# A change to a kernel

A Trainium2 kernel in raw Bass. Each change is traced through the code before it is run; then its result is given, and at the end why.

## The inputs

From the reference program:

~~~python
D_MODEL = 1024
BATCH = 1
SEQ = 512
DEPTH = 1
DEC_BATCH = 8
DEC_SEQ = 1
PAST_LEN = 4096
PAGE_SIZE = 128
D_RNN = D_MODEL
RG_BLOCKS = 16
RG_BW = D_RNN // RG_BLOCKS
CONV_W = 4
RG_C = 8.0
GLA_HEADS = 4
GLA_DK = D_MODEL // 2
GLA_DV = D_MODEL
GLA_DKH = GLA_DK // GLA_HEADS
GLA_DVH = GLA_DV // GLA_HEADS
GLA_RANK = 16
GLA_TAU = 16.0
GLA_CHUNK = 64
N_GROUPS = 4
EXP_PER_GROUP = 8
N_EXPERTS = N_GROUPS * EXP_PER_GROUP
D_EXPERT = 512
TOP_K = 2
MOE_BLOCK = 128
ALPHA = (2.0 * DEPTH) ** 0.25
BETA = (8.0 * DEPTH) ** -0.25
LN_EPS = 1e-5
RMS_EPS = 1e-6
N_IN = 2 * D_RNN + 2 * GLA_DK + 2 * GLA_DV + GLA_RANK + 2 * D_MODEL
kernel_name = 'hawk_gla_hiermoe_deepnorm_adaln_step'
F32 = jnp.float32
~~~

The reference program's inputs, by name, type and shape:

~~~text
x_prompt: float32 [1, 512, 1024]
x_sample: float32 [8, 1, 1024]
state_conv: float32 [1, 8, 3, 1024]
state_rglru: float32 [1, 8, 1024]
state_gla: float32 [1, 8, 4, 128, 256]
c_prompt: float32 [1, 1024]
c_sample: float32 [8, 1024]
w_mod: float32 [1, 1024, 6144]
b_mod: float32 [1, 6144]
w_in: float32 [1, 1024, 7184]
b_in: float32 [1, 7184]
conv_w: float32 [1, 4, 1024]
conv_b: float32 [1, 1024]
rg_wa: float32 [1, 16, 64, 64]
rg_ba: float32 [1, 1024]
rg_wx: float32 [1, 16, 64, 64]
rg_bx: float32 [1, 1024]
rg_lambda: float32 [1, 1024]
gla_wa2: float32 [1, 16, 512]
gla_ba: float32 [1, 512]
gla_norm_g: float32 [1, 256]
p_a: float32 [1, 1024, 1024]
p_b: float32 [1, 1024, 1024]
w_o: float32 [1, 1024, 1024]
ln1_g: float32 [1, 1024]
ln1_b: float32 [1, 1024]
w_grp: float32 [1, 1024, 4]
b_grp: float32 [1, 4]
w_exp: float32 [1, 1024, 32]
b_exp: float32 [1, 32]
we_gate: float32 [1, 32, 1024, 512]
we_up: float32 [1, 32, 1024, 512]
we_down: float32 [1, 32, 512, 1024]
ln2_g: float32 [1, 1024]
ln2_b: float32 [1, 1024]
~~~

## The kernel

This version passes the check below. Parts that the changes do not touch are left out, as marked.

~~~python
from contextlib import ExitStack
import concourse.bass as bass
from concourse import mybir
F32 = mybir.dt.float32
I32 = mybir.dt.int32
ACT = mybir.ActivationFunctionType
ALU = mybir.AluOpType
AX = mybir.AxisListType.X
P = 128
D = 1024
KD = D // P
T = 512
NS = 8
NT = T + NS
HALF = NT // 2
TILES = 5
CONV = 4
HEADS = 4
DKH = 128
DVH = 256
CH = 64
NCH = T // CH
RANK = 16
TAU = 16.0
NG = 4
EPG = 8
NE = NG * EPG
DE = 512
CAP = 64
PAIRS = 2 * NT
NBLK = 48
TW = NBLK + 2
SPLITS = 9
OOB = 1 << 20
ALPHA = 2.0 ** 0.25
LN_EPS = 1e-5
RMS_EPS = 1e-6
BIG = 1e30
WT = KD * 512
R_C = 0
R_CONVST = 9
R_H0 = 33
R_CONVW = 41
R_CONVB = 45
R_BA = 46
R_BX = 47
R_LAM = 48
R_BIN = 49
R_MISC = 56
ROWS = 57
# ... lines 51 to 78 left out
JOBS = plan_jobs()
INDEX = {job: n for n, job in enumerate(JOBS)}
WTILES = ([("w_mod", m * 512) for m in range(12)]
# ... lines 82 to 85 left out
MOD_TILES = 12
def ring_slot(t):
    return t % 3 if t < MOD_TILES else t % 2
def ring_plan():
    last, turns, plan = {}, {}, []
    for t in range(len(WTILES)):
        s = ring_slot(t)
        turns[s] = turns.get(s, 0) + 1
        plan.append((s, last.get(s), turns[s]))
        last[s] = t
    return plan
RING = ring_plan()
def build(nc, t, outs):
    (y_prompt, y_sample, new_conv_p, new_rg_p, new_gla_p, new_conv_s, new_rg_s, new_gla_s) = outs
    hf_dram = nc.dram_tensor("hf_scratch", (NT, D), F32, kind="Internal").ap()
    table_dram = nc.dram_tensor("table_scratch", (CAP * TW, 2), I32, kind="Internal").ap()
    pair_dram = nc.dram_tensor("pair_scratch", (PAIRS, D), F32, kind="Internal").ap()
    with ExitStack() as ctx:
        sem_names = {}
        def sem(name):
            sem_names[name] = ctx.enter_context(nc.semaphore(name))
            return sem_names[name]
        MEM = 53100
        mem = ctx.enter_context(nc.sbuf_tensor("mem", [P, MEM], F32))
        ps = ctx.enter_context(nc.psum_tensor("ps", [P, 8, 512], F32))
        def area(at, *shape):
            n = 1
            for s in shape:
                n *= s
            v = mem[:, at:at + n]
            if len(shape) == 2:
                v = v.rearrange("p (a b) -> p a b", b=shape[1])
            if len(shape) == 3:
                v = v.rearrange("p (a b c) -> p a b c", b=shape[1], c=shape[2])
            return v
        ring = [area(s * WT, KD, 512) for s in range(6)]
        B = 3 * WT
        hT = area(B, KD, NT)
        O = area(B + 4160, KD, NT)
        TB = B + 8320
# ... lines 126 to 132 left out
        A = area(A0, KD, NT)
        Q = area(A0 + 4160, KD, NT)
        Z0 = A0 + 8320
        Z = area(Z0, KD, NT)
        L = area(Z0, HEADS, NT)
        K2 = area(Z0 + 2080, HEADS, NT)
        EX = area(TB, HEADS, NT)
# ... lines 140 to 144 left out
        S = [area(Z0, HEADS, DVH), area(Z0 + 1040, HEADS, DVH)]
# ... lines 146 to 156 left out
        xT = [area(Z0 + 512 * j, KD, CAP) for j in range(2)]
        sg = [area(Z0 + 1024 + 512 * j, DE) for j in range(2)]
        act = [area(Z0 + 2048 + 512 * j, DE) for j in range(2)]
        acT = [area(Z0 + 3072 + 256 * j, 4, CAP) for j in range(2)]
# ... lines 161 to 165 left out
        small = [Z0 + 4160]
        def keep(*shape):
            n = 1
            for s in shape:
                n *= s
            v = area(small[0], *shape)
            small[0] += n
            assert small[0] <= MEM, small[0]
            return v
        ident = keep(P)
        ones = keep(P)
# ... lines 177 to 180 left out
        cs = keep(KD, 9)
        modT = keep(16, 9)
        alpha_w = keep(KD, RANK)
        route_w = keep(KD, NG + NE)
        route_b = keep(NG + NE)
        lam = keep(6, 8)
        rl = keep(KD, 11)
        hl = keep(KD, 9)
        tmp8 = keep(4, 8)
        qs = keep(HEADS, NS)
        ela = keep(HEADS, NS)
        dec = keep(HEADS, NCH)
        bt = keep(HEADS, NCH)
        stats = keep(2, 6)
        mv = keep(4)
        wpair = keep(TILES, 2)
        wa2 = area(2 * WT + 2048, 512)
        al = area(2 * WT + 2560, NT)
        scan_mask = area(2 * WT + 3080, NT)
        v_samp = area(2 * WT, D)
        v_samp = keep(D)
        rt = [TB]
        def rtmp(*shape):
            n = 1
            for s in shape:
                n *= s
            v = area(rt[0], *shape)
            rt[0] += n
            assert rt[0] <= TB + 3968
            return v
        LG = rtmp(TILES, NG + NE)
        j4 = rtmp(NG)
        j32 = rtmp(NE)
        m64 = rtmp(SPLITS)
        g_eq = rtmp(TILES, NG)
        g_e = rtmp(TILES, NG)
        g_m = rtmp(12, TILES)
        ml = rtmp(TILES, NE)
        e_eq = rtmp(TILES, NE)
        OH = rtmp(TILES, 2, NE)
        M = rtmp(TILES, NE)
        rank = rtmp(TILES, NE)
        cnt = rtmp(4, NE)
        many = rtmp(NE, SPLITS)
        prod = rtmp(TILES, 2, NE)
        r1 = rtmp(TILES, 2)
        b1 = rtmp(TILES, 2)
        q1 = rtmp(TILES, 2)
        ge = rtmp(TILES * 2, SPLITS - 1)
        blk_f = rtmp(NBLK)
        iota_i = rtmp(64)
        addr_f = rtmp(TILES, 2)
        addr_i = keep(TILES, 2).bitcast(I32)
        payload = keep(TILES, 2, 2).bitcast(I32)
        blk_i = keep(NBLK + 1).bitcast(I32)
        idx = area(Z0 + 3584, TW, 2).bitcast(I32)
        gidx = [area(Z0 + 3700 + j, 1).bitcast(I32) for j in range(2)]
        sidx = [area(Z0 + 3702 + j, 1).bitcast(I32) for j in range(2)]
        oobt = area(2 * WT, TW * 2).bitcast(I32)
        outrow = area(2 * WT + 1024, 2, D)
        job_done = sem("job_done")
        slot_free = [sem(f"slot_free{s}") for s in range(3)]
# ... lines 243 to 254 left out
        dve_step = sem("dve_step")
# ... lines 256 to 310 left out
        m_ready = sem("m_ready")
        iotas = sem("iotas")
        addr_ready = sem("addr_ready")
        table_clear = sem("table_clear")
        oob_ready = sem("oob_ready")
        table_filled = sem("table_filled")
        blocks_ready = sem("blocks_ready")
        pair = lambda name: [sem(f"{name}{j}") for j in range(2)]
        we_in = [sem(f"we_in{s}") for s in range(6)]
        xg_clear = sem("xg_clear")
        idx_copied = sem("idx_copied")
        xg_in = pair("xg_in")
        moved = pair("moved")
        xt_done = pair("xt_done")
        xT_ready = pair("xT_ready")
        gu_done = pair("gu_done")
        sg_ready = pair("sg_ready")
        act_ready = pair("act_ready")
        tr_done = pair("tr_done")
        acT_ready = pair("acT_ready")
        dn_done = pair("dn_done")
        y_ready = pair("y_ready")
        started = sem("started")
        scattered = sem("scattered")
        pe_turns = sem("pe_turns")
        pool_turns = sem("pool_turns")
        ln2_in = sem("ln2_in")
        yp_in = [sem(f"yp_in{i}") for i in range(TILES)]
        yw_ready = sem("yw_ready")
        fin_q = sem("fin_q")
        fin_a = sem("fin_a")
        norm_ready = sem("norm_ready")
        y_out_ready = sem("y_out_ready")
        out_sem = sem("out_sem")
        STARTS_AT_ONE = [s for l in (xt_done, xT_ready, gu_done, act_ready, tr_done, acT_ready, dn_done, y_ready)
                         for s in l]
        def rows(i):
            return P if i < 4 else NS
        def slot_banks(job):
            s = 2 * (INDEX[job] % 3)
            return ps[:, s:s + 2, :]
        def two_halves(job):
            return slot_banks(job)[:, :, 0:HALF]
        def halves(v):
            return v.rearrange("p (h n) -> p h n", h=2)
        def await_job(eng, job):
            eng.wait_ge(job_done, INDEX[job] + 1)
        def freed(job):
            return slot_free[INDEX[job] % 3]
        block = ctx.enter_context(nc.Block())
        @block.sync
        def _(sp):
            sp.dma_start(x_tok[0:NS, 4, :], t["x_sample"].rearrange("b o d -> (b o) d")).then_inc(x_in, 16)
            sp.dma_start(x_tok[:, 0:4, :], t["x_prompt"][0].rearrange("(i p) d -> p i d", p=P)).then_inc(x_in, 16)
            def load_tile(n):
                name, col = WTILES[n]
                s, before, _ = RING[n]
                if before is not None:
                    sp.wait_ge(w_used, before + 1)
                sp.dma_start(ring[s], t[name][0][:, col:col + 512].rearrange("(k p) n -> p k n", p=P))\
                  .then_inc(w_in_slot[s], 16)
            for n in range(MOD_TILES + 8):
                load_tile(n)
            def load_state(b):
                if b >= 2:
                    sp.wait_ge(st_out[b % 2], 16 * (b // 2))
                    sp.wait_ge(job_done, INDEX[("os", b - 2)] + 1)
                else:
                    sp.wait_ge(job_done, INDEX[("kt", 3)] + 1)
                    sp.wait_ge(kt_ready, 1)
                sp.dma_start(st[b % 2], t["state_gla"][0, b].rearrange("h k v -> k h v")).then_inc(st_in[b % 2], 16)
# ... lines 382 to 396 left out
            sp.wait_ge(outs_ready, 2)
            sp.dma_start(new_rg_p[0], outrow[0:1, 1, :]).then_inc(out_sem, 16)
            sp.dma_start(new_rg_s[0], outrow[1:9, 1, :]).then_inc(out_sem, 16)
            for i in range(TILES):
                sp.wait_ge(hf_ready, i + 1)
                sp.dma_start(hf_dram[i * P:i * P + rows(i), :], hf[i % 2][0:rows(i), :]).then_inc(hf_out[i % 2], 16)
            sp.wait_ge(blocks_ready, 1)
            sp.wait_ge(started, 1)
            n = sp.value_load(blk_i[0:1, NBLK:NBLK + 1], min_val=0, max_val=NBLK)
            sp.wait_ge(out_sem, 16 * 4)
            with sp.Fori(0, NBLK // 2) as i:
                for j in range(2):
                    with sp.If(n > i * 2 + j):
                        e = sp.value_load(blk_i[0:1, bass.ds(i * 2 + j, 1)], min_val=0, max_val=NE - 1)
                        sp.wait_ge(gu_done[j], i + 1)
                        for s, w in ((0, "we_gate"), (1, "we_up")):
                            sp.dma_start(ring[3 * j + s], t[w][0, bass.ds(e, 1)].rearrange("o (p k) n -> p (o k) n", p=P))\
                              .then_inc(we_in[3 * j + s], 16)
                        sp.wait_ge(dn_done[j], i + 1)
                        if j == 1:
                            sp.wait_ge(addr_ready, 1)
                        sp.dma_start(ring[3 * j + 2].rearrange("p k n -> p (k n)"),
                                     t["we_down"][0, bass.ds(e, 1)].rearrange("o (p k) n -> p (o k n)", p=P))\
                          .then_inc(we_in[3 * j + 2], 16)
            sp.wait_ge(scattered, 1)
            for i in range(TILES):
                r = rows(i)
                sp.dma_start(yp[i][0:r], pair_dram[2 * P * i:2 * P * i + 2 * r, :].rearrange("(p k) d -> p k d", k=2))\
                  .then_inc(yp_in[i], 16)
            for v, name in enumerate(("ln2_g", "ln2_b")):
                sp.dma_start(ln2[:, v, :], t[name][0:1, :].to_broadcast([P, D])).then_inc(ln2_in, 16)
            for i in range(TILES):
                sp.wait_ge(y_out_ready, i + 1)
                r = rows(i)
                dst = y_prompt[0][i * P:i * P + r, :] if i < 4 else y_sample.rearrange("b o d -> (b o) d")
                sp.dma_start(dst, ft[i][0:r, :]).then_inc(out_sem, 16)
            sp.wait_ge(out_sem, 16 * (4 + TILES))
# ... lines 434 to 437 left out
        def _(pool):
            steps = [0]
            def link(ins):
                steps[0] += 1
                ins.then_inc(pool_step, 1)
                pool.wait_ge(pool_step, steps[0])
            link(pool.memset(packrows[0:ROWS, :], 0.0))
            pool.sem_inc(rows_clear, 1)
            link(pool.memset(ident[:], 0.0))
            link(pool.memset(ones[:], 1.0))
            link(pool.memset(maskT[:], 1.0))
            link(pool.affine_select(out=ident[:], in_=ident[:], compare_op=ALU.not_equal, fill=1.0, base=0,
                               pattern=[[-1, P]], channel_multiplier=1))
            link(pool.affine_select(out=upper[:], in_=ones[:], compare_op=ALU.is_ge, fill=0.0, base=-1,
                               pattern=[[1, P]], channel_multiplier=-1))
            link(pool.affine_select(out=sel8[0:9, :], in_=ones[0:9, :], compare_op=ALU.is_ge, fill=0.0, base=-8,
                               pattern=[[0, P]], channel_multiplier=1))
            for q in range(2):
# ... lines 456 to 471 left out
            pool.wait_ge(o_done, NCH)
            pool.iota(oobt[0:CAP, :], pattern=[[0, TW * 2]], base=OOB, channel_multiplier=0).then_inc(oob_ready, 1)
            pool.wait_ge(oob_ready, 1)
            pool.dma_start(table_dram.rearrange("(p b) c -> p (b c)", p=CAP), oobt[0:CAP, :]).then_inc(table_clear, 16)
            pool.wait_ge(yb_ready, KD)
            ii = iota_i.bitcast(I32)
            link(pool.iota(ii[:, 0:NG], pattern=[[1, NG]], base=-99, channel_multiplier=0))
            link(pool.tensor_copy(j4[:], ii[:, 0:NG]))
            link(pool.iota(ii[:, 0:NE], pattern=[[1, NE]], base=-99, channel_multiplier=0))
            link(pool.tensor_copy(j32[:], ii[:, 0:NE]))
            link(pool.iota(ii[:, 0:SPLITS], pattern=[[CAP, SPLITS]], base=0, channel_multiplier=0))
            link(pool.tensor_copy(m64[:], ii[:, 0:SPLITS]))
            link(pool.iota(ii[:, 0:NBLK], pattern=[[1, NBLK]], base=0, channel_multiplier=0))
            link(pool.tensor_copy(blk_f[:], ii[:, 0:NBLK]))
            for k in range(2):
                link(pool.iota(payload[:, :, k, 0], pattern=[[P, TILES]], base=0, channel_multiplier=1))
                link(pool.iota(payload[:, :, k, 1], pattern=[[2 * P, TILES]], base=k, channel_multiplier=2))
            link(pool.memset(LG[:, 4, :], 0.0))
            pool.sem_inc(iotas, 1)
            for s in STARTS_AT_ONE:
                pool.sem_inc(s, 1)
            pool.sem_inc(started, 1)
            pool.wait_ge(addr_ready, 1)
            pool.wait_ge(table_clear, 16)
            for i in range(TILES):
                for k in range(2):
                    pool.indirect_dma_start(
                        table_dram, bass.IndirectOffsetOnAxis(ap=addr_i[0:rows(i), i, k:k + 1], axis=0),
                        payload[0:rows(i), i, k, :], None).then_inc(table_filled, 16)
            for j in range(2):
                link(pool.memset(xg[j][0:CAP, :], 0.0))
            pool.wait_ge(table_filled, 16 * 2 * TILES)
            tv = table_dram.rearrange("(p b) c -> p b c", p=CAP)
            for j in range(2):
                h = TW // 2
                pool.dma_start(idx[0:CAP, j * h:j * h + h, :], tv[:, j * h:j * h + h, :]).then_inc(moved[j], 16)
            pool.wait_ge(moved[0], 16)
            pool.wait_ge(moved[1], 16)
            for j in range(2):
                pool.wait_ge(hf_out[j], 16 * (3 - j))
            def gather(j):
                pool.sem_inc(pool_turns, 1)
                pool.indirect_dma_start(xg[j][0:CAP, :], None, hf_dram,
                                        bass.IndirectOffsetOnAxis(ap=gidx[j][0:CAP, 0:1], axis=0),
                                        bounds_check=NT - 1, oob_is_err=False).then_inc(xg_in[j], 16)
            for j in range(2):
                pool.tensor_copy(gidx[j][0:CAP, :], idx[0:CAP, j, 0:1]).then_inc(idx_copied, 1)
                pool.wait_ge(idx_copied, j + 1)
                gather(j)
            pool.wait_ge(blocks_ready, 1)
            n = pool.value_load(blk_i[0:1, NBLK:NBLK + 1], min_val=0, max_val=NBLK)
            with pool.Fori(0, NBLK // 2) as i:
                for j in range(2):
                    with pool.If(n > i * 2 + j):
                        pool.wait_ge(xt_done[j], i + 2)
                        pool.tensor_copy(gidx[j][0:CAP, :], idx[0:CAP, bass.ds(i * 2 + (j + 2), 1), 0:1]
                                         .rearrange("p o c -> p (o c)")).then_inc(idx_copied, 1)
                        pool.wait_ge(idx_copied, i * 4 + (2 * j + 3))
                        gather(j)
                        pool.wait_ge(moved[j], i * 16 + 16)
                        pool.tensor_copy(sidx[j][0:CAP, :], idx[0:CAP, bass.ds(i * 2 + j, 1), 1:2]
                                         .rearrange("p o c -> p (o c)")).then_inc(idx_copied, 1)
                        pool.wait_ge(idx_copied, i * 4 + (2 * j + 4))
                        pool.wait_ge(y_ready[j], i * 2 + 3)
                        pool.sem_inc(pool_turns, 1)
                        pool.indirect_dma_start(
                            pair_dram, bass.IndirectOffsetOnAxis(ap=sidx[j][0:CAP, 0:1], axis=0),
                            yb[j][0:CAP, :], None, bounds_check=PAIRS - 1, oob_is_err=False).then_inc(moved[j], 16)
            with pool.Fori(0, NBLK // 2) as i:
                for j in range(2):
                    with pool.If(n > i * 2 + j):
                        pool.wait_ge(moved[j], i * 16 + 32)
                        pool.sem_inc(pool_turns, 1)
            pool.sem_inc(scattered, 1)
        @block.scalar
        def _(sc):
            steps = [0]
            def link(ins):
                steps[0] += 1
                ins.then_inc(act_step, 1)
                sc.wait_ge(act_step, steps[0])
# ... lines 553 to 562 left out
            for c0, m, src in ((0, 512, t["gla_ba"]), (512, 256, t["gla_norm_g"]), (768, RANK, b_in[:, 5120:5136])):
                sc.dma_start(packrows[R_MISC:R_MISC + 1, c0:c0 + m], src).then_inc(pack_in, 16)
            sc.dma_start(mod_sb[0:9, :], t["b_mod"][0:1, :].to_broadcast([9, 6 * D])).then_inc(bmod_in, 16)
            sc.dma_start(alpha_w[:], t["w_in"][0][:, 5120:5136].rearrange("(k p) n -> p k n", p=P)).then_inc(small_in, 16)
            sc.dma_start(route_w[:, :, 0:NG], t["w_grp"][0].rearrange("(k p) n -> p k n", p=P)).then_inc(small_in, 16)
            sc.dma_start(route_w[:, :, NG:NG + NE], t["w_exp"][0].rearrange("(k p) n -> p k n", p=P)).then_inc(small_in, 16)
            sc.dma_start(route_b[:, 0:NG], t["b_grp"][0:1, :].to_broadcast([P, NG])).then_inc(small_in, 16)
            sc.dma_start(route_b[:, NG:NG + NE], t["b_exp"][0:1, :].to_broadcast([P, NE])).then_inc(small_in, 16)
            sc.dma_start(new_conv_s[0, :, 0:2, :], t["state_conv"][0][:, 1:3, :]).then_inc(s_out, 16)
            await_job(sc, ("pack", 0))
# ... lines 573 to 594 left out
            def evacuate(job, out, func, bias, ready, half_view=True):
                await_job(sc, job)
                src = two_halves(job)
                sc.activation(halves(out), src, func, bias=bias).then_inc(freed(job), 1)
                return ready
            def sqrt_step(c):
                sc.wait_ge(th_ready, c + 1)
                sc.activation(rg["sq"][c % 2], rg["th"][c % 2], ACT.Sqrt).then_inc(sqrt_ready, 1)
# ... lines 603 to 674 left out
            def square(h):
                if h >= 2:
                    await_job(sc, ("ss", h - 2))
                sc.activation(sq[h % 2], O[:, 2 * h:2 * h + 2, :], ACT.Square).then_inc(sq_ready, 1)
            def root(h):
                sc.wait_ge(var_ready, h + 1)
                sc.activation(rms[h % 2], rms[h % 2], ACT.Sqrt).then_inc(rms_ready, 1)
            def gate(c):
                await_job(sc, ("gg", c))
                if c >= 2:
                    sc.wait_ge(yb_ready, c - 1)
                link(sc.activation(halves(gt[c % 2]), two_halves(("gg", c)), ACT.Silu,
                                   bias=fp[:, c, R_BIN + 4:R_BIN + 5]))
                sc.sem_inc(freed(("gg", c)), 1)
                sc.sem_inc(gt_ready, 1)
# ... lines 690 to 723 left out
            for v, name in enumerate(("ln1_g", "ln1_b")):
                sc.dma_start(lnp[:, v, :], t[name][0:1, :].to_broadcast([P, D])).then_inc(lnp_in, 16)
            for i in range(TILES):
                for k in range(2):
# ... lines 728 to 738 left out
            sc.wait_ge(ge_q, 2)
            sc.activation(g_m[:, 6, :], g_m[:, 5, :], ACT.Exp).then_inc(ge_a, 1)
            sc.wait_ge(blocks_ready, 1)
            sc.wait_ge(started, 1)
            sc.wait_ge(xt_done[0], 2)
            sc.activation(xT[0], ps[:, 0, :].rearrange("p (k n) -> p k n", k=KD), ACT.Copy).then_inc(xT_ready[0], 1)
            n = sc.value_load(blk_i[0:1, NBLK:NBLK + 1], min_val=0, max_val=NBLK)
            with sc.Fori(0, NBLK // 2) as i:
                for j in range(2):
                    with sc.If(n > i * 2 + j):
                        sc.wait_ge(gu_done[j], i + 2)
                        sc.wait_ge(act_ready[j], i + 1)
                        sc.activation(sg[j][CAP:2 * CAP, :], ps[0:CAP, 2 + j, :], ACT.Silu).then_inc(sg_ready[j], 1)
                        sc.wait_ge(xt_done[1 - j], i + (2 + j))
                        sc.wait_ge(gu_done[1 - j], i + (1 + j))
                        sc.activation(xT[1 - j], ps[:, 1 - j, :].rearrange("p (k n) -> p k n", k=KD), ACT.Copy)\
                          .then_inc(xT_ready[1 - j], 1)
                        sc.wait_ge(tr_done[j], i + 2)
                        sc.wait_ge(dn_done[j], i + 1)
                        sc.activation(acT[j], ps[:, 6 + j, 0:4 * CAP].rearrange("p (k n) -> p k n", k=4), ACT.Copy)\
                          .then_inc(acT_ready[j], 1)
                        sc.wait_ge(dn_done[j], i + 2)
                        sc.wait_ge(moved[j], i * 16 + 16)
                        sc.activation(yb[j][0:CAP, 512:1024], ps[CAP:2 * CAP, 4 + j, :], ACT.Copy).then_inc(y_ready[j], 1)
            for i in range(TILES):
                r = rows(i)
                sc.wait_ge(yp_in[i], 16)
                sc.activation(yp[i][0:r, 0, :], yp[i][0:r, 0, :], ACT.Copy, scale=wpair[0:r, i, 0:1]).then_inc(yw_ready, 1)
# ... lines 767 to 771 left out
        def _(v):
            steps = [0]
            def link(ins):
                steps[0] += 1
                ins.then_inc(dve_step, 1)
                v.wait_ge(dve_step, steps[0])
            roots = [0]
            def layer_stats(x, r, ask, answer):
                link(v.bn_stats(stats[0:r, 0, :], x[:, 0:512]))
                link(v.bn_stats(stats[0:r, 1, :], x[:, 512:1024]))
                link(v.bn_aggr(mv[0:r, 0:2], stats[0:r].rearrange("p a b -> p (a b)")))
                v.tensor_scalar_add(mv[0:r, 1:2], mv[0:r, 1:2], LN_EPS).then_inc(ask, 1)
                roots[0] += 1
                v.wait_ge(answer, roots[0])
                link(v.reciprocal(mv[0:r, 3:4], mv[0:r, 2:3]))
            def normalise(out, x, r):
                return v.tensor_scalar(out, x, mv[0:r, 0:1], mv[0:r, 3:4], ALU.subtract, ALU.mult)
# ... lines 789 to 804 left out
            def add_mod(m):
                await_job(v, ("mod", m))
                cols = mod_sb[0:9, m * 512:(m + 1) * 512]
                link(v.tensor_tensor(cols, cols, slot_banks(("mod", m))[0:9, 0, :], ALU.add))
                v.sem_inc(freed(("mod", m)), 1)
# ... lines 810 to 895 left out
            for n in range(NCH):
# ... lines 897 to 904 left out
                v.sem_inc(attm_ready, 1)
                await_job(v, ("ds", n))
                if n >= 1:
                    v.wait_ge(o_done, n)
# ... lines 909 to 916 left out
                v.sem_inc(freed(("ds", n)), 1)
# ... lines 918 to 928 left out
            def variance(h):
                await_job(v, ("ss", h))
                link(v.tensor_scalar(halves(rms[h % 2]), two_halves(("ss", h)), 1.0 / DVH, RMS_EPS, ALU.mult, ALU.add))
                v.sem_inc(freed(("ss", h)), 1)
                v.sem_inc(var_ready, 1)
            def rescale(h):
                v.wait_ge(rms_ready, h + 1)
                link(v.reciprocal(rms[h % 2][:], rms[h % 2][:]))
                for d in range(2):
                    link(v.scalar_tensor_tensor(O[:, 2 * h + d, :], O[:, 2 * h + d, :], fp[:, 4 + d, R_MISC:R_MISC + 1],
                                                rms[h % 2][:], ALU.mult, ALU.mult))
            def gate(c):
                v.wait_ge(gt_ready, c + 1)
                link(v.tensor_tensor(O[:, c, :], O[:, c, :], gt[c % 2][:], ALU.mult))
                v.sem_inc(yb_ready, 1)
# ... lines 944 to 974 left out
            def modvec(k, i):
                return bc[:, k, :] if i < 4 else mod_sb[0:NS, (2 + k) * D:(3 + k) * D]
            def add_route_bias(i):
                r = rows(i)
                await_job(v, ("lg", i))
                if i == 4:
                    v.wait_ge(iotas, 1)
                link(v.tensor_tensor(LG[0:r, i, :], slot_banks(("lg", i))[0:r, 0, 0:NG + NE], route_b[0:r, :], ALU.add))
                v.sem_inc(freed(("lg", i)), 1)
# ... lines 984 to 1010 left out
            GL = LG[:, :, 0:NG]
            EL = LG[:, :, NG:NG + NE].rearrange("p t (g e) -> p t g e", g=NG)
# ... lines 1013 to 1015 left out
            def first_of(eq, jb, low, oh, n):
                link(v.tensor_tensor(eq, eq, jb, ALU.mult))
                link(v.tensor_reduce(low, eq, AX, ALU.min))
                link(v.tensor_tensor(oh, jb, bro(low, n), ALU.is_equal))
            link(v.tensor_reduce(g_m[:, 0, :], GL, AX, ALU.max))
            link(v.tensor_tensor(g_e[:], GL, bro(g_m[:, 0, :], NG), ALU.subtract))
            v.sem_inc(ge_q, 1)
            link(v.tensor_tensor(g_eq[:], GL, bro(g_m[:, 0, :], NG), ALU.is_equal))
            link(v.tensor_tensor(g_eq[:], g_eq[:], j4b, ALU.mult))
            link(v.tensor_reduce(g_m[:, 1, :], g_eq[:], AX, ALU.min))
            link(v.tensor_tensor(g_eq[:], j4b, bro(g_m[:, 1, :], NG), ALU.is_equal))
            v.wait_ge(ge_a, 1)
            link(v.tensor_reduce(g_m[:, 2, :], g_e[:], AX, ALU.add))
            link(v.reciprocal(g_m[:, 2, :], g_m[:, 2, :]))
            mlg = ml.rearrange("p t (g e) -> p t g e", g=NG)
            for i in range(TILES):
                gb = g_eq[:, i, :].unsqueeze(2).to_broadcast([P, NG, EPG])
                link(v.tensor_tensor(mlg[:, i], EL[:, i], gb, ALU.mult))
                link(v.tensor_scalar(e_eq[:, i, :].rearrange("p (g e) -> p g e", g=NG), gb, -1.0, BIG, ALU.add, ALU.mult))
            link(v.tensor_tensor(ml[:], ml[:], e_eq[:], ALU.add))
            for k in range(2):
                link(v.tensor_reduce(g_m[:, 3 + k, :], ml[:], AX, ALU.max))
                link(v.tensor_tensor(e_eq[:], ml[:], bro(g_m[:, 3 + k, :], NE), ALU.is_equal))
                first_of(e_eq[:], j32b, g_m[:, 7, :], OH[:, :, k, :], NE)
# ... lines 1040 to 1052 left out
            link(v.tensor_copy(rank[:], rk[:, 0:TILES, :]))
            cb = rk[:, TILES, :].unsqueeze(2).to_broadcast([P, NE, SPLITS])
            link(v.tensor_tensor(many[:], cb, m64.unsqueeze(1).to_broadcast([P, NE, SPLITS]), ALU.is_gt))
            link(v.tensor_reduce(cnt[:, 0, :], many[:], AX, ALU.add))
            link(v.tensor_tensor_scan(cnt[:, 1, :], ones[:, 0:NE], cnt[:, 0, :], 0.0, ALU.mult, ALU.add))
            link(v.tensor_tensor(cnt[:, 2, :], cnt[:, 1, :], cnt[:, 0, :], ALU.subtract))
            big = area(B, NBLK, NE)
            link(v.tensor_tensor(big[0:1], cnt[0:1, 1, :].unsqueeze(1).to_broadcast([1, NBLK, NE]),
                                 blk_f[0:1, :].unsqueeze(2).to_broadcast([1, NBLK, NE]), ALU.is_le))
            link(v.tensor_reduce(blk_f[0:1, :], big[0:1], AX, ALU.add))
            link(v.tensor_scalar_min(blk_f[0:1, :], blk_f[0:1, :], float(NE - 1)))
            link(v.tensor_copy(blk_i[0:1, 0:NBLK], blk_f[0:1, :]))
            link(v.tensor_copy(blk_i[0:1, NBLK:NBLK + 1], cnt[0:1, 1, NE - 1:NE]))
            v.sem_inc(blocks_ready, 1)
            for k in range(2):
                link(v.tensor_tensor(prod[:, :, k, :], OH[:, :, k, :], rank[:], ALU.mult))
            link(v.tensor_reduce(r1[:], prod[:], AX, ALU.add))
            for k in range(2):
                link(v.tensor_tensor(prod[:, :, k, :], OH[:, :, k, :],
                                     cnt[:, 2, :].unsqueeze(1).to_broadcast([P, TILES, NE]), ALU.mult))
            link(v.tensor_reduce(b1[:], prod[:], AX, ALU.add))
            r1f = r1.rearrange("p t k -> p (t k)")
            link(v.tensor_tensor(ge[:], r1f.unsqueeze(2).to_broadcast([P, 2 * TILES, SPLITS - 1]),
                                 m64[:, 1:SPLITS].unsqueeze(1).to_broadcast([P, 2 * TILES, SPLITS - 1]), ALU.is_ge))
            link(v.tensor_reduce(q1.rearrange("p t k -> p (t k)"), ge[:], AX, ALU.add))
            link(v.scalar_tensor_tensor(addr_f[:], r1[:], float(TW), b1[:], ALU.mult, ALU.add))
            link(v.scalar_tensor_tensor(addr_f[:], q1[:], float(1 - CAP * TW), addr_f[:], ALU.mult, ALU.add))
            link(v.tensor_copy(addr_i[:], addr_f[:]))
            v.sem_inc(addr_ready, 1)
            n = v.value_load(blk_i[0:1, NBLK:NBLK + 1], min_val=0, max_val=NBLK)
            with v.Fori(0, NBLK // 2) as i:
                for j in range(2):
                    with v.If(n > i * 2 + j):
                        v.wait_ge(sg_ready[j], i + 1)
                        v.wait_ge(tr_done[j], i + 1)
                        v.tensor_tensor(act[j][0:CAP, :], sg[j][CAP:2 * CAP, :], ps[CAP:2 * CAP, 2 + j, :], ALU.mult)\
                         .then_inc(act_ready[j], 1)
                        v.wait_ge(dn_done[j], i + 2)
                        v.wait_ge(moved[j], i * 16 + 16)
                        v.tensor_copy(yb[j][0:CAP, 0:512], ps[0:CAP, 4 + j, :]).then_inc(y_ready[j], 1)
            v.wait_ge(ln2_in, 32)
            roots[0] = 0
            for i in range(TILES):
                r = rows(i)
# ... lines 1097 to 1108 left out
        def _(pe):
            def start(job):
                n = INDEX[job]
                if n >= 3:
                    pe.wait_ge(slot_free[n % 3], n // 3)
                return slot_banks(job)
            def done(ins):
                ins.then_inc(job_done, 1)
            tiles = [0]
            def weight_tile():
                s, _, turn = RING[tiles[0]]
                tiles[0] += 1
                pe.wait_ge(w_in_slot[s], 16 * turn)
                return ring[s]
            def tile_used():
                pe.sem_inc(w_used, 1)
            def project(job, w, col, m, src, k_blocks=KD):
                out = start(job)
                for h in range(2):
                    for k in range(k_blocks):
                        ins = pe.matmul(out[0:m, h, 0:HALF], w[:, k, col:col + m],
                                        src[:, k, h * HALF:(h + 1) * HALF], start=(k == 0), stop=(k == k_blocks - 1))
                done(ins)
# ... lines 1132 to 1161 left out
            def last_of_tile(job):
                pe.wait_ge(job_done, INDEX[job] + 1)
                tile_used()
# ... lines 1165 to 1197 left out
            def v_transpose(c):
                pe.wait_ge(vf_ready, c + 1)
                out = start(("vt", c))
                for i in range(4):
                    pe.transpose(out[:, 0, i * P:(i + 1) * P], vf[c % 2][:, i * P:(i + 1) * P], ident[:])
                done(pe.transpose(out[0:NS, 1, 0:P], vf[c % 2][:, T:NT], ident[:]))
# ... lines 1204 to 1258 left out
            def squares(h):
                pe.wait_ge(sq_ready, h + 1)
                out = start(("ss", h))
                for half in range(2):
                    for d in range(2):
                        ins = pe.matmul(out[:, half, 0:HALF], ones[:], sq[h % 2][:, d, half * HALF:(half + 1) * HALF],
                                        start=(d == 0), stop=(d == 1))
                done(ins)
# ... lines 1267 to 1327 left out
            for i in range(TILES + 1):
                o = out[:, 0, i * NE:(i + 1) * NE]
                for k in range(min(i, TILES)):
                    r = rows(k)
                    pe.matmul(o, ones[0:r, :], M[0:r, k, :], start=(k == 0), stop=(i == TILES and k == TILES - 1))
                if i < TILES:
                    r = rows(i)
                    pe.matmul(o, upper[0:r, :], M[0:r, i, :], start=(i == 0), stop=True)
            done(pe.matmul(out[:, 0, 480:512], ones[:], M[:, 0, :], start=True, stop=True))
            def transpose_rows(j):
                pe.sem_inc(pe_turns, 1)
                for k in range(KD):
                    ins = pe.transpose(ps[:, j, k * CAP:(k + 1) * CAP],
                                       xg[j][0:CAP, :].rearrange("s (p k) -> s k p", k=KD)[:, k, :], ident[0:CAP, 0:CAP])
                ins.then_inc(xt_done[j], 1)
            pe.wait_ge(started, 1)
            pe.wait_ge(blocks_ready, 1)
            pe.wait_ge(xg_in[0], 16)
            transpose_rows(0)
            n = pe.value_load(blk_i[0:1, NBLK:NBLK + 1], min_val=0, max_val=NBLK)
            with pe.Fori(0, NBLK // 2) as i:
                for j in range(2):
                    with pe.If(n > i * 2 + j):
                        pe.wait_ge(xT_ready[j], i + 2)
                        pe.wait_ge(act_ready[j], i + 1)
                        pe.wait_ge(we_in[3 * j], i * 16 + 16)
                        pe.wait_ge(we_in[3 * j + 1], i * 16 + 16)
                        for k in range(KD):
                            for q in range(2):
                                ins = pe.matmul(ps[CAP * q:CAP * q + CAP, 2 + j, :], xT[j][:, k, :], ring[3 * j + q][:, k, :],
                                                start=(k == 0), stop=(k == KD - 1))
                        ins.then_inc(gu_done[j], 1)
                        pe.wait_ge(xg_in[1 - j], i * 16 + 16 * (1 + j))
                        pe.wait_ge(xT_ready[1 - j], i + (1 + j))
                        transpose_rows(1 - j)
                        pe.wait_ge(act_ready[j], i + 2)
                        pe.wait_ge(acT_ready[j], i + 1)
                        pe.sem_inc(pe_turns, 1)
                        for k in range(4):
                            ins = pe.transpose(ps[:, 6 + j, k * CAP:(k + 1) * CAP],
                                               act[j][0:CAP, :].rearrange("s (p k) -> s k p", k=4)[:, k, :],
                                               ident[0:CAP, 0:CAP])
                        ins.then_inc(tr_done[j], 1)
                        pe.wait_ge(acT_ready[j], i + 2)
                        pe.wait_ge(y_ready[j], i * 2 + 1)
                        pe.wait_ge(we_in[3 * j + 2], i * 16 + 16)
                        wd = ring[3 * j + 2].rearrange("p k n -> p (k n)").rearrange("p (k n) -> p k n", k=4)
                        for k in range(4):
                            for q in range(2):
                                ins = pe.matmul(ps[CAP * q:CAP * q + CAP, 4 + j, :], acT[j][:, k, :],
                                                wd[:, k, q * 512:(q + 1) * 512], start=(k == 0), stop=(k == 3))
                        ins.then_inc(dn_done[j], 1)
_INS = ["x_prompt", "x_sample", "state_conv", "state_rglru", "state_gla", "c_prompt", "c_sample", "w_mod", "b_mod",
        "w_in", "b_in", "conv_w", "conv_b", "rg_wa", "rg_ba", "rg_wx", "rg_bx", "rg_lambda", "gla_wa2", "gla_ba",
        "gla_norm_g", "p_a", "p_b", "w_o", "ln1_g", "ln1_b", "w_grp", "b_grp", "w_exp", "b_exp", "we_gate", "we_up",
        "we_down", "ln2_g", "ln2_b"]
_OUTS = [(1, T, D), (NS, 1, D), (1, 1, CONV - 1, D), (1, 1, D), (1, 1, HEADS, DKH, DVH), (1, NS, CONV - 1, D),
         (1, NS, D), (1, NS, HEADS, DKH, DVH)]
def kernel(**inputs):
    import numpy as np
    import concourse.bacc as bacc
    from concourse.bass_utils import run_bass_kernel_spmd as run
    nc = bacc.Bacc("TRN2", target_bir_lowering=False, num_devices=1)
    arrays, t = {}, {}
    for name in _INS:
        a = np.ascontiguousarray(inputs[name])
        arrays[f"in_{name}"] = a
        t[name] = nc.dram_tensor(f"in_{name}", a.shape, mybir.dt.from_np(a.dtype), kind="ExternalInput").ap()
    outs = [nc.dram_tensor(f"out_{i}", s, F32, kind="ExternalOutput").ap() for i, s in enumerate(_OUTS)]
# ... lines 1397 to 1400 left out
~~~

## The check

Each version is built for the chip and then run in the instruction-level simulator with its race detector on. The run must end, and the outputs must be finite and agree with the reference within bounds. A version can fail by a data race, a semaphore race, a deadlock, NaN or inf, wrong values, a read of memory that it has not written, or a refusal by the build. The simulator fills memory that was never written with NaN and refuses most reads of bytes that still belong to an earlier tile. The race detector takes semaphore waits and drains, with what follows from them, as order. Queue order serves between TensorE's matmuls and transposes, except in the row-tile case below; on another engine it does not order a compute instruction's write after an earlier compute instruction's read, whatever the distance. It also counts as data races, when nothing orders them, two engines on one PSUM bank and 32-partition quadrant, reads included; two matmuls from different row tiles of one tiling mode into one bank and quadrant; and two Pool instructions in which different Q7 cores both read or both write the same 16 partitions, the cores being counted from each operand's start partition. A wait on an engine's compute instruction covers its earlier compute instructions. Most reads of SBUF or PSUM bytes last written under another tensor's name are refused, padding included.

## Change 1, to the kernel above

~~~diff
--- before.py
+++ after.py
@@ -220,7 +220,9 @@
         OH = rtmp(TILES, 2, NE)
         M = rtmp(TILES, NE)
         rank = rtmp(TILES, NE)
-        cnt = rtmp(4, NE)
+        cnt = rtmp(5, NE)
+        pl_f = rtmp(2 * NBLK)
+        pl_i = rtmp(2 * NBLK).bitcast(I32)
         many = rtmp(NE, SPLITS)
         prod = rtmp(TILES, 2, NE)
         r1 = rtmp(TILES, 2)
@@ -232,7 +234,10 @@
         addr_f = rtmp(TILES, 2)
         addr_i = keep(TILES, 2).bitcast(I32)
         payload = keep(TILES, 2, 2).bitcast(I32)
-        blk_i = keep(NBLK + 1).bitcast(I32)
+        plan = area(Z0 + 3720, 3 * NBLK + 2 * NE + 2).bitcast(I32)
+        BLK_SLOT, BLK_IN0, BLK_IN1 = 0, NBLK, 2 * NBLK
+        LD_EXPERT, LD_AFTER = 3 * NBLK, 3 * NBLK + NE
+        N_BLK, N_LD = 3 * NBLK + 2 * NE, 3 * NBLK + 2 * NE + 1
         idx = area(Z0 + 3584, TW, 2).bitcast(I32)
         gidx = [area(Z0 + 3700 + j, 1).bitcast(I32) for j in range(2)]
         sidx = [area(Z0 + 3702 + j, 1).bitcast(I32) for j in range(2)]
@@ -314,6 +319,7 @@
         table_clear = sem("table_clear")
         oob_ready = sem("oob_ready")
         table_filled = sem("table_filled")
+        loads_ready = sem("loads_ready")
         blocks_ready = sem("blocks_ready")
         pair = lambda name: [sem(f"{name}{j}") for j in range(2)]
         we_in = [sem(f"we_in{s}") for s in range(6)]
@@ -323,12 +329,12 @@
         moved = pair("moved")
         xt_done = pair("xt_done")
         xT_ready = pair("xT_ready")
-        gu_done = pair("gu_done")
+        gu_done = sem("gu_done")
         sg_ready = pair("sg_ready")
         act_ready = pair("act_ready")
         tr_done = pair("tr_done")
         acT_ready = pair("acT_ready")
-        dn_done = pair("dn_done")
+        dn_done = sem("dn_done")
         y_ready = pair("y_ready")
         started = sem("started")
         scattered = sem("scattered")
@@ -342,7 +348,7 @@
         norm_ready = sem("norm_ready")
         y_out_ready = sem("y_out_ready")
         out_sem = sem("out_sem")
-        STARTS_AT_ONE = [s for l in (xt_done, xT_ready, gu_done, act_ready, tr_done, acT_ready, dn_done, y_ready)
+        STARTS_AT_ONE = [s for l in (xt_done, xT_ready, act_ready, tr_done, acT_ready, y_ready)
                          for s in l]
         def rows(i):
             return P if i < 4 else NS
@@ -400,21 +406,24 @@
             for i in range(TILES):
                 sp.wait_ge(hf_ready, i + 1)
                 sp.dma_start(hf_dram[i * P:i * P + rows(i), :], hf[i % 2][0:rows(i), :]).then_inc(hf_out[i % 2], 16)
-            sp.wait_ge(blocks_ready, 1)
+            sp.wait_ge(loads_ready, 1)
             sp.wait_ge(started, 1)
-            n = sp.value_load(blk_i[0:1, NBLK:NBLK + 1], min_val=0, max_val=NBLK)
+            n = sp.value_load(plan[0:1, N_LD:N_LD + 1], min_val=0, max_val=NE)
             sp.wait_ge(out_sem, 16 * 4)
-            with sp.Fori(0, NBLK // 2) as i:
+            for m in range(3):
+                sp.sem_inc(we_in[3 + m], 16)
+            with sp.Fori(0, NE // 2) as i:
                 for j in range(2):
                     with sp.If(n > i * 2 + j):
-                        e = sp.value_load(blk_i[0:1, bass.ds(i * 2 + j, 1)], min_val=0, max_val=NE - 1)
-                        sp.wait_ge(gu_done[j], i + 1)
+                        e = sp.value_load(plan[0:1, bass.ds(i * 2 + (j + LD_EXPERT), 1)], min_val=0, max_val=NE - 1)
+                        after = sp.value_load(plan[0:1, bass.ds(i * 2 + (j + LD_AFTER), 1)], min_val=0, max_val=NBLK)
+                        sp.wait_ge(gu_done, after + 2)
                         for s, w in ((0, "we_gate"), (1, "we_up")):
                             sp.dma_start(ring[3 * j + s], t[w][0, bass.ds(e, 1)].rearrange("o (p k) n -> p (o k) n", p=P))\
                               .then_inc(we_in[3 * j + s], 16)
-                        sp.wait_ge(dn_done[j], i + 1)
+                        sp.wait_ge(dn_done, after + 2)
                         if j == 1:
-                            sp.wait_ge(addr_ready, 1)
+                            sp.wait_ge(blocks_ready, 1)
                         sp.dma_start(ring[3 * j + 2].rearrange("p k n -> p (k n)"),
                                      t["we_down"][0, bass.ds(e, 1)].rearrange("o (p k) n -> p (o k n)", p=P))\
                           .then_inc(we_in[3 * j + 2], 16)
@@ -490,6 +499,8 @@
             pool.sem_inc(iotas, 1)
             for s in STARTS_AT_ONE:
                 pool.sem_inc(s, 1)
+            pool.sem_inc(gu_done, 2)
+            pool.sem_inc(dn_done, 2)
             pool.sem_inc(started, 1)
             pool.wait_ge(addr_ready, 1)
             pool.wait_ge(table_clear, 16)
@@ -519,7 +530,7 @@
                 pool.wait_ge(idx_copied, j + 1)
                 gather(j)
             pool.wait_ge(blocks_ready, 1)
-            n = pool.value_load(blk_i[0:1, NBLK:NBLK + 1], min_val=0, max_val=NBLK)
+            n = pool.value_load(plan[0:1, N_BLK:N_BLK + 1], min_val=0, max_val=NBLK)
             with pool.Fori(0, NBLK // 2) as i:
                 for j in range(2):
                     with pool.If(n > i * 2 + j):
@@ -742,22 +753,22 @@
             sc.wait_ge(started, 1)
             sc.wait_ge(xt_done[0], 2)
             sc.activation(xT[0], ps[:, 0, :].rearrange("p (k n) -> p k n", k=KD), ACT.Copy).then_inc(xT_ready[0], 1)
-            n = sc.value_load(blk_i[0:1, NBLK:NBLK + 1], min_val=0, max_val=NBLK)
+            n = sc.value_load(plan[0:1, N_BLK:N_BLK + 1], min_val=0, max_val=NBLK)
             with sc.Fori(0, NBLK // 2) as i:
                 for j in range(2):
                     with sc.If(n > i * 2 + j):
-                        sc.wait_ge(gu_done[j], i + 2)
+                        sc.wait_ge(gu_done, i * 2 + (j + 3))
                         sc.wait_ge(act_ready[j], i + 1)
                         sc.activation(sg[j][CAP:2 * CAP, :], ps[0:CAP, 2 + j, :], ACT.Silu).then_inc(sg_ready[j], 1)
                         sc.wait_ge(xt_done[1 - j], i + (2 + j))
-                        sc.wait_ge(gu_done[1 - j], i + (1 + j))
+                        sc.wait_ge(gu_done, i * 2 + (j + 2))
                         sc.activation(xT[1 - j], ps[:, 1 - j, :].rearrange("p (k n) -> p k n", k=KD), ACT.Copy)\
                           .then_inc(xT_ready[1 - j], 1)
                         sc.wait_ge(tr_done[j], i + 2)
-                        sc.wait_ge(dn_done[j], i + 1)
+                        sc.wait_ge(dn_done, i * 2 + (j + 1))
                         sc.activation(acT[j], ps[:, 6 + j, 0:4 * CAP].rearrange("p (k n) -> p k n", k=4), ACT.Copy)\
                           .then_inc(acT_ready[j], 1)
-                        sc.wait_ge(dn_done[j], i + 2)
+                        sc.wait_ge(dn_done, i * 2 + (j + 3))
                         sc.wait_ge(moved[j], i * 16 + 16)
                         sc.activation(yb[j][0:CAP, 512:1024], ps[CAP:2 * CAP, 4 + j, :], ACT.Copy).then_inc(y_ready[j], 1)
             for i in range(TILES):
@@ -1056,14 +1067,24 @@
             link(v.tensor_reduce(cnt[:, 0, :], many[:], AX, ALU.add))
             link(v.tensor_tensor_scan(cnt[:, 1, :], ones[:, 0:NE], cnt[:, 0, :], 0.0, ALU.mult, ALU.add))
             link(v.tensor_tensor(cnt[:, 2, :], cnt[:, 1, :], cnt[:, 0, :], ALU.subtract))
+            link(v.tensor_scalar_min(cnt[:, 3, :], cnt[:, 0, :], 1.0))
+            link(v.tensor_tensor_scan(cnt[:, 4, :], ones[:, 0:NE], cnt[:, 3, :], 0.0, ALU.mult, ALU.add))
             big = area(B, NBLK, NE)
-            link(v.tensor_tensor(big[0:1], cnt[0:1, 1, :].unsqueeze(1).to_broadcast([1, NBLK, NE]),
-                                 blk_f[0:1, :].unsqueeze(2).to_broadcast([1, NBLK, NE]), ALU.is_le))
-            link(v.tensor_reduce(blk_f[0:1, :], big[0:1], AX, ALU.add))
-            link(v.tensor_scalar_min(blk_f[0:1, :], blk_f[0:1, :], float(NE - 1)))
-            link(v.tensor_copy(blk_i[0:1, 0:NBLK], blk_f[0:1, :]))
-            link(v.tensor_copy(blk_i[0:1, NBLK:NBLK + 1], cnt[0:1, 1, NE - 1:NE]))
-            v.sem_inc(blocks_ready, 1)
+            def counted(limits, values, weights, n, out):
+                b = big[0:1, 0:n, :]
+                link(v.tensor_tensor(b, values.unsqueeze(1).to_broadcast([1, n, NE]),
+                                     limits.unsqueeze(2).to_broadcast([1, n, NE]), ALU.is_le))
+                if weights is not None:
+                    link(v.tensor_tensor(b, b, weights.unsqueeze(1).to_broadcast([1, n, NE]), ALU.mult))
+                link(v.tensor_reduce(out, b, AX, ALU.add))
+            counted(blk_f[0:1, 0:NE], cnt[0:1, 4, :], None, NE, pl_f[0:1, 0:NE])
+            link(v.tensor_scalar_min(plan[0:1, LD_EXPERT:LD_EXPERT + NE], pl_f[0:1, 0:NE], float(NE - 1)))
+            link(v.tensor_scalar_add(pl_f[0:1, NE:2 * NE], blk_f[0:1, 0:NE], -1.0))
+            counted(pl_f[0:1, NE:2 * NE], cnt[0:1, 4, :], cnt[0:1, 0, :], NE, pl_f[0:1, 0:NE])
+            link(v.tensor_copy(plan[0:1, LD_AFTER:LD_AFTER + NE], pl_f[0:1, 0:NE]))
+            link(v.tensor_copy(plan[0:1, N_BLK:N_BLK + 1], cnt[0:1, 1, NE - 1:NE]))
+            link(v.tensor_copy(plan[0:1, N_LD:N_LD + 1], cnt[0:1, 4, NE - 1:NE]))
+            v.sem_inc(loads_ready, 1)
             for k in range(2):
                 link(v.tensor_tensor(prod[:, :, k, :], OH[:, :, k, :], rank[:], ALU.mult))
             link(v.tensor_reduce(r1[:], prod[:], AX, ALU.add))
@@ -1079,7 +1100,16 @@
             link(v.scalar_tensor_tensor(addr_f[:], q1[:], float(1 - CAP * TW), addr_f[:], ALU.mult, ALU.add))
             link(v.tensor_copy(addr_i[:], addr_f[:]))
             v.sem_inc(addr_ready, 1)
-            n = v.value_load(blk_i[0:1, NBLK:NBLK + 1], min_val=0, max_val=NBLK)
+            counted(blk_f[0:1, :], cnt[0:1, 1, :], cnt[0:1, 3, :], NBLK, pl_f[0:1, 0:NBLK])
+            link(v.tensor_copy(pl_i[0:1, 0:NBLK], pl_f[0:1, 0:NBLK]))
+            one = lambda c, x, y, o1, o2: link(v.tensor_scalar(plan[0:1, c:c + NBLK], pl_i[0:1, 0:NBLK], x, y, o1, o2))
+            link(v.tensor_single_scalar(pl_i[0:1, NBLK:2 * NBLK], pl_i[0:1, 0:NBLK], 1, ALU.bitwise_and))
+            link(v.tensor_scalar_mul(plan[0:1, BLK_SLOT:BLK_SLOT + NBLK], pl_i[0:1, NBLK:2 * NBLK], 3 * WT))
+            for at, plus in ((BLK_IN0, 2), (BLK_IN1, 3)):
+                link(v.tensor_scalar_add(pl_i[0:1, NBLK:2 * NBLK], pl_i[0:1, 0:NBLK], plus))
+                link(v.tensor_single_scalar(plan[0:1, at:at + NBLK], pl_i[0:1, NBLK:2 * NBLK], 1, ALU.logical_shift_right))
+            v.sem_inc(blocks_ready, 1)
+            n = v.value_load(plan[0:1, N_BLK:N_BLK + 1], min_val=0, max_val=NBLK)
             with v.Fori(0, NBLK // 2) as i:
                 for j in range(2):
                     with v.If(n > i * 2 + j):
@@ -1087,7 +1117,7 @@
                         v.wait_ge(tr_done[j], i + 1)
                         v.tensor_tensor(act[j][0:CAP, :], sg[j][CAP:2 * CAP, :], ps[CAP:2 * CAP, 2 + j, :], ALU.mult)\
                          .then_inc(act_ready[j], 1)
-                        v.wait_ge(dn_done[j], i + 2)
+                        v.wait_ge(dn_done, i * 2 + (j + 3))
                         v.wait_ge(moved[j], i * 16 + 16)
                         v.tensor_copy(yb[j][0:CAP, 0:512], ps[0:CAP, 4 + j, :]).then_inc(y_ready[j], 1)
             v.wait_ge(ln2_in, 32)
@@ -1340,23 +1370,38 @@
                     ins = pe.transpose(ps[:, j, k * CAP:(k + 1) * CAP],
                                        xg[j][0:CAP, :].rearrange("s (p k) -> s k p", k=KD)[:, k, :], ident[0:CAP, 0:CAP])
                 ins.then_inc(xt_done[j], 1)
+            def gate_up(j, slot):
+                for k in range(KD):
+                    for q in range(2):
+                        ins = pe.matmul(ps[CAP * q:CAP * q + CAP, 2 + j, :], xT[j][:, k, :], ring[3 * slot + q][:, k, :],
+                                        start=(k == 0), stop=(k == KD - 1))
+                ins.then_inc(gu_done, 1)
+            def down(j, slot):
+                wd = ring[3 * slot + 2].rearrange("p k n -> p (k n)").rearrange("p (k n) -> p k n", k=4)
+                for k in range(4):
+                    for q in range(2):
+                        ins = pe.matmul(ps[CAP * q:CAP * q + CAP, 4 + j, :], acT[j][:, k, :],
+                                        wd[:, k, q * 512:(q + 1) * 512], start=(k == 0), stop=(k == 3))
+                ins.then_inc(dn_done, 1)
             pe.wait_ge(started, 1)
             pe.wait_ge(blocks_ready, 1)
             pe.wait_ge(xg_in[0], 16)
             transpose_rows(0)
-            n = pe.value_load(blk_i[0:1, NBLK:NBLK + 1], min_val=0, max_val=NBLK)
+            n = pe.value_load(plan[0:1, N_BLK:N_BLK + 1], min_val=0, max_val=NBLK)
             with pe.Fori(0, NBLK // 2) as i:
                 for j in range(2):
                     with pe.If(n > i * 2 + j):
                         pe.wait_ge(xT_ready[j], i + 2)
                         pe.wait_ge(act_ready[j], i + 1)
-                        pe.wait_ge(we_in[3 * j], i * 16 + 16)
-                        pe.wait_ge(we_in[3 * j + 1], i * 16 + 16)
-                        for k in range(KD):
-                            for q in range(2):
-                                ins = pe.matmul(ps[CAP * q:CAP * q + CAP, 2 + j, :], xT[j][:, k, :], ring[3 * j + q][:, k, :],
-                                                start=(k == 0), stop=(k == KD - 1))
-                        ins.then_inc(gu_done[j], 1)
+                        lies = pe.value_load(plan[0:1, bass.ds(i * 2 + j + BLK_SLOT, 1)], min_val=0, max_val=3 * WT)
+                        in0 = pe.value_load(plan[0:1, bass.ds(i * 2 + j + BLK_IN0, 1)], min_val=1, max_val=NE)
+                        in1 = pe.value_load(plan[0:1, bass.ds(i * 2 + j + BLK_IN1, 1)], min_val=1, max_val=NE)
+                        for m in range(2):
+                            pe.wait_ge(we_in[m], in0 * 16)
+                            pe.wait_ge(we_in[3 + m], in1 * 16)
+                        for slot in range(2):
+                            with pe.If(lies < 1 if slot == 0 else lies > 0):
+                                gate_up(j, slot)
                         pe.wait_ge(xg_in[1 - j], i * 16 + 16 * (1 + j))
                         pe.wait_ge(xT_ready[1 - j], i + (1 + j))
                         transpose_rows(1 - j)
@@ -1370,13 +1415,11 @@
                         ins.then_inc(tr_done[j], 1)
                         pe.wait_ge(acT_ready[j], i + 2)
                         pe.wait_ge(y_ready[j], i * 2 + 1)
-                        pe.wait_ge(we_in[3 * j + 2], i * 16 + 16)
-                        wd = ring[3 * j + 2].rearrange("p k n -> p (k n)").rearrange("p (k n) -> p k n", k=4)
-                        for k in range(4):
-                            for q in range(2):
-                                ins = pe.matmul(ps[CAP * q:CAP * q + CAP, 4 + j, :], acT[j][:, k, :],
-                                                wd[:, k, q * 512:(q + 1) * 512], start=(k == 0), stop=(k == 3))
-                        ins.then_inc(dn_done[j], 1)
+                        pe.wait_ge(we_in[2], in0 * 16)
+                        pe.wait_ge(we_in[5], in1 * 16)
+                        for slot in range(2):
+                            with pe.If(lies < 1 if slot == 0 else lies > 0):
+                                down(j, slot)
 _INS = ["x_prompt", "x_sample", "state_conv", "state_rglru", "state_gla", "c_prompt", "c_sample", "w_mod", "b_mod",
         "w_in", "b_in", "conv_w", "conv_b", "rg_wa", "rg_ba", "rg_wx", "rg_bx", "rg_lambda", "gla_wa2", "gla_ba",
         "gla_norm_g", "p_a", "p_b", "w_o", "ln1_g", "ln1_b", "w_grp", "b_grp", "w_exp", "b_exp", "we_gate", "we_up",
~~~

### Trace

1. Hunks in order.
   - `cnt` grows to 5 rows; new `pl_f`, `pl_i` of 96 words each come from `rtmp`.
   - `blk_i` is replaced by `plan`, 210 words at `Z0 + 3720`, with column constants.
   - New semaphore `loads_ready`; `gu_done` and `dn_done` become single semaphores and leave `STARTS_AT_ONE`.
   - SP: waits `loads_ready`, pre-increments `we_in[3..5]` by 16, loops over loads (at most 32) instead of blocks, and waits `gu_done`/`dn_done` at `after + 2`. Before `ring[5]`, `blocks_ready` replaces `addr_ready`.
   - Pool: increments `gu_done` and `dn_done` by 2; reads `N_BLK` from `plan`.
   - ScalarE: waits renumbered to block counts.
   - DVE: load plan computed before `loads_ready`; block plan after `addr_ready`, then `blocks_ready`; the `dn_done` wait is renumbered.
   - PE: `gate_up` and `down` over two weight slots, chosen by `If(lies ...)`, with waits at `in0*16` and `in1*16`.

2. Space. The `rtmp` words are 180+4+32+9+20+20+60+160+160+320+160+160, then `cnt` 160, `pl_f`+`pl_i` 192, `many` 288, `prod` 320, 30, 80, 48, 64, 10. That totals 2477, under the 3968 asserted. `keep` shrinks by 49 words.

3. Does `plan` overlap a neighbour in Z? It covers Z0+3720 to Z0+3930. `acT` ends at Z0+3584, `idx` at Z0+3684, `sidx` at Z0+3704, and `small` starts at Z0+4160. No printed block-phase buffer meets it. The last earlier use of `Z` by other names lies partly in omitted lines and is not judged.

4. Is the load plan right? Row 3 is min(blocks, 1) and row 4 its running sum, so row 4 gives the count of non-empty experts up to e. `LD_EXPERT[t]` counts experts with row 4 <= t, which is the index of non-empty expert t. For blocks 2,0,1: row 4 is 1,1,2; t=0 gives 0, t=1 gives 2. Correct.
   `LD_AFTER[t]` sums row 0 where row 4 <= t-1. t=0 gives 0, t=1 gives 0 (only empty experts can have row 4 <= 0), and t=2 gives the blocks of the first load. So load t waits for all blocks of loads 0 to t-2, the prior users of its slot among them. Correct.

5. Is the block plan right? `counted(blk_f, row 1, row 3)` gives load index l for block b. The slot word is (l & 1)*12288. `in0 = (l+2)>>1`, `in1 = (l+3)>>1`: l=0 gives 1,1; l=1 gives 1,2; l=2 gives 2,2; l=31 gives 16,17. With the 16 put on `we_in[3..5]`, l=0 passes slot 1's wait from the pre-increment alone, and l=1 needs 32, its own load. Values fit the declared ranges. `blk_f` is no longer overwritten, so it is still 0..47 here. The lambda `one` is unused.

6. Semaphore counts on `gu_done`. Start is 2; after block b it is b+3. ScalarE's `i * 2 + (j + 3)` is b+3, this block; `i * 2 + (j + 2)` is the block before; `dn_done` at b+1 is block b-2, the last reader of `acT[j]`. DVE's b+3 matches. For b=0: 3, 2, 1; for b=47: 50, 49, 48. The Pool increments precede `started`, for which PE, ScalarE and SP wait, so the two incrementers are ordered.

7. Can two loads in flight fill one `we_in` count? The Trainium skill's DMA page warns that two DMAs sharing a semaphore can satisfy a wait early. Load t+2 on the same slot waits for the blocks of load t to finish, and those waited for load t in full, so only one is in flight. The same page asks that a DMA semaphore be 0 at its first DMA use; `sp.sem_inc(we_in[3 + m], 16)` breaks that advice. SP issues the increment before the loads, so the arithmetic holds, but whether the check objects to it stays open.

8. SP's earlier start. SP now starts at `loads_ready` rather than once all routing is done. Which bytes does it overwrite? Load 0 goes to `ring[0..2]`. Load 1 goes to `ring[3]`, `ring[4]`, and after `blocks_ready`, `ring[5]`. `ring[s]` is at s*WT with WT = 4096 and `B = 3 * WT`, so `ring[3]` begins exactly at B. `ring[5]` spans B+8192 to B+12288 and holds TB = B+8320, the routing scratch; `sp.wait_ge(blocks_ready, 1)` protects that.

9. What else lives at B? `big = area(B, NBLK, NE)` spans B to B+1536, inside `ring[3]` (B to B+4096). Its first two uses, for `LD_EXPERT` and `LD_AFTER`, are linked before `v.sem_inc(loads_ready, 1)`. The third, `counted(blk_f[0:1, :], cnt[0:1, 1, :], cnt[0:1, 3, :], NBLK, pl_f[0:1, 0:NBLK])`, runs after `addr_ready`. It writes all 1536 words on partition 0, multiplies them in place and reduces them.

10. Is load 1 into `ring[3]` held until then? SP's waits before it, for i=0, j=1, are:
   - `loads_ready >= 1`, which comes before the third use;
   - `started >= 1`, Pool, incremented before Pool's wait for `addr_ready`;
   - `out_sem >= 64`, output stores;
   - for j=0, `gu_done >= 2` and `dn_done >= 2`, both met by Pool's starting 2;
   - for j=1, `gu_done >= after + 2` with after = 0, again 2.

   The `blocks_ready` wait under `if j == 1` stands after the gate and up DMAs, so it covers only `ring[5]`. PE cannot hold SP either, since `gu_done` is already 2. Nothing orders the DMA into B..B+4096, partition 0 included, against DVE's third use of `big`.

11. Does that load happen? `n > 1` needs two non-empty experts; 1040 pairs over 32 experts with 48 blocks allowed give that on any ordinary routing. The DMA's 128 partitions cover partition 0. The conflict is DVE write and read against DMA write on the same words. If the bytes really interleave, `big` or the gate weights of slot 1 would be wrong, a later symptom of the same fault.

12. Remaining places. PE reads `plan` after `blocks_ready`; so do Pool and ScalarE. SP reads only load columns, written before `loads_ready`; the later DVE writes go to columns 0 to 143. PE's two `If` arms use complementary conditions on `lies`, 0 or 12288, so exactly one gate-up and one down run per block. PSUM banks per j are as before. No cycle appears: blocks 0 and 1 need loads 0 and 1, which need only the starting 2 and `blocks_ready`, while DVE reaches `blocks_ready` without waiting on any load.

13. Forecast. Plan arithmetic, counts and space hold. Step 10's missing order is present on every schedule with two loads, and is met as soon as load 1 is issued, before any wrong result could be compared. The pre-increment of DMA semaphores and the builder's treatment of nested `If` remain smaller doubts. A data race on `ring[3]` against `big` is expected.

Verdict before the run: it fails with a data race (chance of passing: 5 in 100).

### Result

The version failed with a data race.

~~~text
RaceCondition: Single-core race (core 0)
WRITE(mem) without proper synchronization with prior op WRITE(mem) which is DVE instruction #537, but this WRITE is only synchronized with DVE instructions through #525. The current op is SDMA packets on HWDGE queue of SP (qSPDynamicHW) engines 0,1,2,3,4,5,6,7,8,9,10,11,12,13,14,15 (#63 on engine 0).
Prior Instruction I-2731 : DVE TensorTensor out=[dt.float32@mem_set+12288:[[53100, 1], [1, 1536]]] in=[dt.float32@mem_set+21925:[[53100, 1], [0, 48], [1, 32]], dt.float32@mem_set+22963:[[53100, 1], [1, 48], [0, 32]]] op=AluOpType.is_le  update:S[dve_step]++1
Current Instruction I-281 :  SP DMACopy out=[dt.float32@mem_set+12288:[[53100, 128], [1, 4096]], R64[SP_bcreg0_lo:SP_bcreg0_hi]] in=[dt.float32@in_we_gate_set:R[SP_tmp_279][[4096, 128], [1, 4096]], R64[SP_bcreg0_lo:SP_bcreg0_hi]] queue=qSPDynamicHW mode=Copy oob_is_err=True cce_op=AluOpType.bypass single_packet=False ant_dge_precooked=True  update:S[we_in3]+=16
~~~

## Trying a fix

Steps 9 and 10 found this: DVE #537 is the late third `counted`, writing 1536 words at 12288, and SP's `we_gate` load is synchronized only through #525. `loads_ready` must follow the last use of `big`; moving that call before it keeps load 1 early.

~~~diff
--- before.py
+++ after.py
@@ -1085,4 +1085,5 @@
             link(v.tensor_copy(plan[0:1, N_BLK:N_BLK + 1], cnt[0:1, 1, NE - 1:NE]))
             link(v.tensor_copy(plan[0:1, N_LD:N_LD + 1], cnt[0:1, 4, NE - 1:NE]))
+            counted(blk_f[0:1, :], cnt[0:1, 1, :], cnt[0:1, 3, :], NBLK, pl_f[0:1, 0:NBLK])
             v.sem_inc(loads_ready, 1)
             for k in range(2):
@@ -1101,5 +1102,4 @@
             link(v.tensor_copy(addr_i[:], addr_f[:]))
             v.sem_inc(addr_ready, 1)
-            counted(blk_f[0:1, :], cnt[0:1, 1, :], cnt[0:1, 3, :], NBLK, pl_f[0:1, 0:NBLK])
             link(v.tensor_copy(pl_i[0:1, 0:NBLK], pl_f[0:1, 0:NBLK]))
             one = lambda c, x, y, o1, o2: link(v.tensor_scalar(plan[0:1, c:c + NBLK], pl_i[0:1, 0:NBLK], x, y, o1, o2))
~~~

All three uses of `big` now finish before `loads_ready`, so both loads into `ring[3]` and `ring[4]` follow them. `pl_f` is free once `LD_AFTER` has been copied, and it keeps its result until the `pl_i` copy; `ring[5]` over that scratch still waits for `blocks_ready`. No count or space changes. Risks left are the integer shifts, the writes of `plan` columns 0 to 143 and the nested `If`, which the first failure may have hidden. Chance of passing: 76 in 100.

The patched version passed the check.

The run confirms that the late use of `big` was the fault; the patched version passed, and was not run on a chip. The patch cures it. Three more linked DVE operations now precede `loads_ready`, so load 0 waits for them too. Another place to mend is the `if j == 1` wait for `blocks_ready`, put ahead of the gate and up DMAs; that would hold back load 1's gate and up too. So `loads_ready` need not itself follow the last use of `big`, as the try says it must: while `big` lies on `ring[3]`, load 1 has to wait for that use by some signal.

## Why change 1 failed

The rule that decides the case, that a DMA and a DVE access to the same words, at least one of them a write, need an order made by waits, comes from the message and from the Trainium skill's architecture page, which says that engines synchronise only through semaphores. In the passing kernel the printed use of `big` preceded `blocks_ready`, and SP waited for that before its loop. On a chip the missing order could corrupt the plan or expert weights (not run).

The trace in hindsight. Steps 9 and 10 decided it and hold. Step 8 is false in saying that SP now starts earlier than before, "rather than once all routing is done": in the passing kernel SP's loop waited for `blocks_ready`, which DVE signalled before the address work, at the place where `loads_ready` now stands. What moved is DVE's block-plan work, from before that point to after it. Step 12 is false in its word "only": loads 0 and 1 also need `loads_ready`, `started` and `out_sem`, as step 10 lists, and block 1 needs load 1 only where its expert differs from that of block 0. The 2477 scratch words, the 210 words of `plan` and the `in0`/`in1` values recount.

Step 3 left earlier users of `Z` to omitted lines. The doubts of steps 7 and 13, the 16 put on `we_in` before its first DMA and the nested `If`, are settled for the check: the patched version keeps both. That pass does not settle the skill page's advice about a zero semaphore for the chip. Step 11's later symptom, wrong `big` or weights, was not observed.

To carry over. When the signal that a load waits for is replaced or scratch work is moved behind it, list every scratch area aliased onto the load's destination and check that its last use, including uses the change adds, precedes the new signal or another signal that the load waits for, as `blocks_ready` does for `ring[5]`.
